# A change to a kernel

A Trainium2 kernel in raw Bass. Each change is traced through the code before it is run; then its result is given, and at the end why.

## The inputs

From the reference program:

~~~python
D_MODEL = 1024
BATCH = 1
SEQ = 512
DEPTH = 1
MIX_W = 1024
CONV_K = 3
CONV_GROUPS = 8
N_HEADS = 16
HEAD_DIM = 64
N_KV = 4
HPG = N_HEADS // N_KV
KV_W = N_KV * HEAD_DIM
L_CMP = 32
STRIDE_CMP = 16
CMP_HIDDEN = 128
L_SEL = 64
N_SEL_BLOCKS = 16
WINDOW = 512
Q_BLOCK = 16
CHUNK = 128
GM_GROUPS = 8
GM_GW = MIX_W // GM_GROUPS
N_BRANCH = 3
EPS = 1e-6
NEG = -1e30
A_OFF = 0
A_COLS = 4 * MIX_W
B_OFF = A_OFF + A_COLS
B_COLS = 2 * MIX_W + 6 * KV_W + 3 * N_HEADS
C_OFF = B_OFF + B_COLS
C_COLS = 3 * MIX_W
G_OFF = C_OFF + C_COLS
G_COLS = N_BRANCH * D_MODEL
IN_COLS = G_OFF + G_COLS
_first_inputs = first_inputs
_narrow_inputs = first_inputs
N_META = 16
BLOCK_Q = 128
SB_HEADS = 4
SP_HEADS = 4
IDX_HEADS = 8
IDX_DIM = 32
TOPK_MAX = 256
DF_HEADS = 4
N_BUCKETS = 32
MAX_DISTANCE = 128
N_BIAS_HEADS = SP_HEADS + DF_HEADS
D_FF = 2816
CONV_WIDTH = 3
NEG_INF = -1e30
SB_W = SB_HEADS * HEAD_DIM
SP_W = SP_HEADS * HEAD_DIM
DF_W = DF_HEADS * 2 * HEAD_DIM
D_IN = sum(SPLITS)
def setup_inputs(seed=0):
    out = dict(first_inputs(seed))
    for name, value in second_inputs(seed + 1).items():
        if name != "x":
            out[name + "_2"] = value
    for name, value in third_inputs(seed + 2).items():
        if name != "x":
            out[name + "_3"] = value
    return out
def setup_inputs(seed=0):
    import zlib
    import numpy as np
    out = dict(_drawn_inputs(seed))
    spreads = {}
    factors = {'lam_k1_2': 4.607,
     'norm_mix_g_3': 2.684,
     'fox_q_norm_g_3': 2.842,
     'fox_k_norm_g_3': 10.315,
     'conv_norm_g_3': 4.849,
     'conv_norm_b_3': 12.338,
     'norm_ffn_g_3': 3.605,
     'ffn_dw_b_3': 2.993}
    for name, (base, spread) in spreads.items():
        noise = np.random.default_rng([zlib.crc32(name.encode()), seed]).standard_normal(out[name].shape)
        drawn = base * np.exp(spread * noise) if base else spread * noise
        out[name] = __import__('jax').numpy.asarray(drawn.astype(out[name].dtype))
    for name, factor in factors.items():
        out[name] = (out[name] * factor).astype(out[name].dtype)
    return out
~~~

## The kernel

This version passes the check below. Parts that the changes do not touch are left out, as marked.

~~~python
import math
from contextlib import ExitStack, contextmanager
import numpy as np
import concourse.bass as bass
from concourse import mybir
F32 = mybir.dt.float32
F32R = mybir.dt.float32r
ALU = mybir.AluOpType
ACT = mybir.ActivationFunctionType
AX_X = mybir.AxisListType.X
P = 128
D = 1024
KT = D // P
S = 512
META = 16
T2 = META + S
HD = 64
# ... lines 18 to 21 left out
MIX = 1024
NH, NKV = 16, 4
# ... lines 24 to 29 left out
HG = 4
# ... lines 31 to 35 left out
LINE = 64
class Chain:
    def __init__(self, eng, done, base=0):
        self.eng, self.done, self.base, self.n = eng, done, base, 0
# ... lines 40 to 52 left out
    def __init__(self, hi, lo):
        self.hi, self.lo = hi, lo
    def tile(self, t, T, rows=P):
        return self.hi[0:rows, t, 0:T], self.lo[0:rows, t, 0:T]
# ... lines 57 to 63 left out
        self.hi_done = nc.alloc_semaphore("weights_hi_done")
        self.lo_done = nc.alloc_semaphore("weights_lo_done")
# ... lines 66 to 71 left out
        at = first + c
# ... lines 73 to 79 left out
        at = first + c
# ... lines 81 to 87 left out
        at = first + c
# ... lines 89 to 97 left out
    for half in range(n):
        cols = slice(half * w, (half + 1) * w)
# ... lines 100 to 105 left out
def home(nc, name, shape, dtype=F32, tight=False):
    size = 4 * math.prod(shape[1:])
    with ExitStack() as ctx:
        tensor = ctx.enter_context(nc.sbuf_tensor(f"{name}_{nc.next_id()}", shape, dtype))
        if 0 < size % LINE <= LINE // 2 and not tight:
            ctx.enter_context(nc.sbuf_tensor(f"gap_{nc.next_id()}", [P, LINE // 8], F32))
        yield tensor
@contextmanager
def phase(nc, run=None):
    sems = [] if run is None else run.sems
    with ExitStack() as ctx:
        def sem(name):
            sems.append(nc.alloc_semaphore(f"{name}_{nc.next_id()}"))
            return sems[-1]
        def sbuf(name, shape, dtype=F32, tight=False):
            return ctx.enter_context(home(nc, name, shape, dtype, tight))
        def psum(name, shape):
            return ctx.enter_context(nc.psum_tensor(f"{name}_{nc.next_id()}", shape, F32))
# ... lines 124 to 129 left out
    def __init__(self, nc, block, sems):
        self.block, self.sems = block, sems
        self.arrived = nc.alloc_semaphore(f"arrived_{nc.next_id()}")
        self.sems.append(self.arrived)
        self.edges, self.dense = 0, None
# ... lines 135 to 139 left out
    def lanes(self, order, lanes, lead=0):
        dense = lanes[0] if isinstance(lanes[0], Dense) else None
# ... lines 142 to 175 left out
        self.dense = dense
# ... lines 177 to 184 left out
    slots, fetches = 0, False
# ... lines 186 to 191 left out
    def dve(self, dve):
        return iter(())
    def pool(self, pool):
        return iter(())
def paced(*spans):
    marks = []
    for lane, (weights, begin, end) in enumerate(spans):
        at, total = 0.0, sum(weights)
# ... lines 200 to 235 left out
class Unit:
    def __init__(self, at, opens, closes, ks, products, act=None, dve=None, store=None, act_after=0, dve_after=0):
        self.at, self.opens, self.closes, self.ks, self.products = at, opens, closes, ks, products
        self.act, self.dve, self.store, self.act_after, self.dve_after = act, dve, store, act_after, dve_after
class Dense(Lane):
    def __init__(self, sem, psum, ws, units, chunks, banks=2, abreast=1, acc=None):
        self.ws, self.units, self.banks, self.abreast = ws, units, banks, abreast
# ... lines 243 to 245 left out
        self.acc = psum("acc", [P, banks, 512]) if acc is None else acc
        self.slots = sum(unit.ks for unit in units) + 1
        self.weights = [1] * self.slots
# ... lines 249 to 306 left out
    def places(self):
        early = self.units[:self.abreast]
        behind = 0 if self.abreast == 1 else 3
        at = sorted((k + (behind if u == self.abreast - 1 else 0), u, k) for u, unit in enumerate(early) for k in range(unit.ks))
# ... lines 311 to 362 left out
def feature_units(ws, at, source, n, w, act=None, dve=None, store=None, ready=None, act_after=0, dve_after=0):
    def unit(half):
        cols = slice(half * w, (half + 1) * w)
# ... lines 366 to 377 left out
def token_units(ws, at, source, tok, act, ready=None):
    nt = (tok + P - 1) // P
    def unit(t):
        rows = min(P, tok - t * P)
        cols = slice(t * P, t * P + rows)
# ... lines 383 to 395 left out
class HeadNorm(Lane):
    def __init__(self, sem, sbuf, psum, k, A, heads, dim, n, w, rows=P, gains=None, sets=1):
        self.k, self.A, self.heads, self.dim, self.n, self.w, self.rows, self.gains = k, A, heads, dim, n, w, rows, gains
# ... lines 399 to 410 left out
        self.slots = 2 * len(heads) + 4
        self.weights = [1] * self.slots
# ... lines 413 to 475 left out
class Part:
    def __init__(self, q, keys, table, values, gate=None, extra=None, penalty=None):
        self.q, self.keys, self.table, self.values = q, keys, table, values
        self.gate, self.extra, self.penalty = gate, extra, penalty
        self.nq, self.nk = q.shape[1], keys.shape[1]
        self.blocks = [(c, min(P, self.nk - c)) for c in range(0, self.nk, P)]
class PairAttend(Lane):
    ITEMS, TURN, WEIGH = 4, 3, 4
    def __init__(self, sem, sbuf, psum, k, groups, wide, longest, tables=None, score_sets=1):
# ... lines 485 to 494 left out
        weights = [1 if joined else 2 for _, _, joined in self.items]
# ... lines 496 to 499 left out
        self.scores_ready, self.max_ready, self.exp_done = sem("scores_ready"), sem("max_ready"), sem("exp_done")
# ... lines 501 to 509 left out
        self.scores = psum("scores", [P, 2 * score_sets, 1024 if wide else 512])
        self.turn = psum("turn", [P, 512])
        self.out_acc = psum("out_acc", [P, 512])
        self.slots = N + self.WEIGH + 1
        self.weights = [item[0].nk for item in self.items] + [P] * (self.WEIGH + 1)
    def two_turns(self, i):
        return self.turns_to[i + 1] - self.turns_to[i] == 2
    def place(self, i, m):
# ... lines 518 to 530 left out
    def pe(self, pe):
        N = len(self.items)
        def scores(i):
# ... lines 534 to 677 left out
class Norm(Lane):
    def __init__(self, sem, sbuf, k, A, source, T, n, w, ready, sums, wide, scale, cut=None, held=None, total=None):
        self.k, self.A, self.source, self.T, self.n, self.w, self.ready = k, A, source, T, n, w, ready
# ... lines 681 to 690 left out
        self.slots = KT + 2
        self.weights = [1] * self.slots
# ... lines 693 to 763 left out
class Scaled(Lane):
    def __init__(self, sem, sbuf, source, gain, scale, halves, T):
        self.source, self.gain, self.scale, self.halves, self.T = source, gain, scale, halves, T
        self.scaled, self.hi_done, self.lo_even, self.lo_odd = sem("scaled"), sem("hi_done"), sem("lo_even"), sem("lo_odd")
        self.lo_first = sem("lo_first")
        self.full = sbuf("full", [P, 4, T])
        self.slots = KT + 1
        self.weights = [1] * self.slots
# ... lines 772 to 798 left out
    def pool(self, pool):
        for t in range(KT):
            if t >= 2 and t % 2 == 0:
                self.rest(pool, t).then_inc(self.lo_even, 1)
            yield
        yield
class Residual(Lane):
    def __init__(self, sem, source, gain, scale, scale_ready, out):
        self.source, self.gain, self.scale, self.scale_ready, self.out = source, gain, scale, scale_ready, out
        self.scaled, self.even, self.odd = sem("scaled"), sem("even"), sem("odd")
        self.slots = KT
        self.weights = [1] * self.slots
# ... lines 811 to 815 left out
    def dve(self, dve):
        self.scale_ready(dve)
        for t in range(KT):
            dve.scalar_tensor_tensor(self.source(t), self.source(t), self.gain(t), self.scale, ALU.mult, ALU.mult).then_inc(self.scaled, 1)
            if t % 2 == 0:
                self.add(dve, t).then_inc(self.even, 1)
            yield
    def pool(self, pool):
        for t in range(KT):
            if t % 2 == 1:
                self.add(pool, t).then_inc(self.odd, 1)
            yield
class Down(Lane):
    def __init__(self, sem, up, ws, source, out):
        self.up, self.ws, self.source, self.out = up, ws, source, out
        self.per = -(-FFT // KT)
        self.first = ws.take(KT * self.per)
        self.added = sem("added")
        self.acc = up.value_acc
        self.slots = KT * self.per + 1
        self.weights = [1] * self.slots
# ... lines 837 to 841 left out
        for i, c, at in self.chunks():
# ... lines 843 to 845 left out
    def pool(self, pool):
        for i, c, at in self.chunks():
            self.ws.rest(pool, self.first, at + AHEAD)
            yield
        yield
    def act(self, act):
        for i, c, at in self.chunks():
# ... lines 853 to 856 left out
        for i, c, at in self.chunks():
# ... lines 858 to 875 left out
        for i, c, at in self.chunks():
# ... lines 877 to 885 left out
class Up(Lane):
    U = 2
    def __init__(self, sem, sbuf, psum, k, ws, h, n, w, conv_w, conv_b, factor, hidden, lead):
        self.k, self.ws, self.h, self.n, self.w, self.conv_w, self.conv_b = k, ws, h, n, w, conv_w, conv_b
# ... lines 890 to 898 left out
        self.slots = FFT
        self.weights = [1] * self.slots
# ... lines 901 to 909 left out
    def pool(self, pool):
        for i in range(FFT):
            for c in (2 * i, 2 * i + 1)[i == 0:]:
                self.ws.rest(pool, self.first, c + AHEAD)
            pool.wait_ge(self.step_done, i + 1)
            pool.tensor_tensor(self.hidden.lo[:, i, :], self.full[:, i % self.U], self.hidden.hi[:, i, :].bitcast(F32), ALU.subtract
                               ).then_inc(self.rest_done, 1)
            yield
# ... lines 918 to 963 left out
def feed_forward(nc, run, k, A, ws, conv_w, conv_b, h, x, n, w, scale, lead, next_norm=None):
# ... lines 965 to 979 left out
class Opening(Lane):
    RING = 8
    def __init__(self, sem, sbuf, psum, k, A, ws, b, const, out, w):
        self.k, self.A, self.ws, self.b, self.const, self.out, self.w = k, A, ws, b, const, out, w
# ... lines 984 to 988 left out
        self.inverted, self.spread, self.scaled, self.hi_done = sem("inverted"), sem("spread"), sem("scaled"), sem("hi_done")
# ... lines 990 to 999 left out
        self.slots = 2 * KT + 4
        self.weights = [1] * self.slots
    def x(self, t):
        return self.b.x[:, t, META:T2]
    def tile(self, i):
        return (i + KT) % (2 * KT) if i < 2 * KT else i
# ... lines 1006 to 1016 left out
    def sp(self, sp):
# ... lines 1018 to 1020 left out
        for part in range(2):
            tiles = slice(part * KT // 2, (part + 1) * KT // 2)
            sp.dma_start(self.b.x[:, tiles, META:T2], self.A["x"][:, tiles, :]).then_inc(self.x_loaded[part], 16)
# ... lines 1024 to 1035 left out
    def act(self, act):
# ... lines 1037 to 1057 left out
        for t in range(KT):
            act.wait_ge(self.scaled, t + 1)
# ... lines 1060 to 1104 left out
    def dve(self, dve):
# ... lines 1106 to 1126 left out
        for t in range(KT):
# ... lines 1128 to 1131 left out
            dve.scalar_tensor_tensor(self.full[:, t % 4, :], self.x(t), ada[:, KT + t:KT + t + 1], self.wide[:, 0:self.w],
                                     ALU.mult, ALU.mult).then_inc(self.scaled, 1)
# ... lines 1134 to 1139 left out
class GateScale(Lane):
    def __init__(self, sem, opening):
        self.opening, self.gate_done = opening, sem("gate_done")
        self.slots = KT + 2
        self.weights = [1] * self.slots
# ... lines 1145 to 1160 left out
class Rests(Lane):
    def __init__(self, sem, tiles, ready):
        self.tiles, self.wait, self.done = tiles, ready, sem("done")
        self.slots = len(tiles)
        self.weights = [1] * self.slots
    def pool(self, pool):
        for i, (full, hi, lo) in enumerate(self.tiles):
            self.wait(pool, i)
            pool.tensor_tensor(lo, full, hi.bitcast(F32), ALU.subtract).then_inc(self.done, 1)
            yield
# ... lines 1171 to 1211 left out
class Compress(Lane):
    fetches = True
    def __init__(self, sem, sbuf, psum, k, A, kv, k_cmp, v_cmp):
        self.k, self.A, self.kv, self.k_cmp, self.v_cmp = k, A, kv, k_cmp, v_cmp
# ... lines 1216 to 1224 left out
        self.acc = psum("acc", [P, 2, 512])
        self.pos_acc = psum("pos_acc", [P, 512])
        self.out = psum("out", [P, 2, 512])
        self.slots = 14
        self.weights = [1] * self.slots
# ... lines 1230 to 1257 left out
    def dve(self, dve):
# ... lines 1259 to 1271 left out
        dve.tensor_copy(self.v_cmp[0:N_CMP, :], self.out[0:N_CMP, 1, 0:NKV * HD]).then_inc(self.copied, 1)
# ... lines 1273 to 1275 left out
        rows = self.by_row[:, a]
# ... lines 1277 to 1291 left out
class Distances(Lane):
    slots, weights, fetches = 2, [1, 1], True
    def __init__(self, sem, k, A, distance, distance_cmp, gates, build, ready):
        self.k, self.A, self.distance, self.distance_cmp, self.gates, self.build, self.ready = k, A, distance, distance_cmp, gates, build, ready
        self.loaded, self.hidden, self.built = sem("loaded"), sem("hidden"), sem("built")
# ... lines 1297 to 1300 left out
    def pool(self, pool):
        pool.wait_ge(self.loaded, 32)
        self.build(pool, 0).then_inc(self.built, 1)
        yield
    def dve(self, dve):
        yield
        self.ready(dve)
        first = self.gates[:, 0, 0:3 * NH:3]
        dve.tensor_scalar(first, first, self.k.sees_cmp, None, ALU.mult).then_inc(self.hidden, 1)
        yield
class SiluCut(Lane):
    def __init__(self, sem, o, z, out):
        self.o, self.z, self.out = o, z, out
        self.opened, self.full_done, self.hi_done, self.lo_even, self.lo_odd = (
            sem("opened"), sem("full_done"), sem("hi_done"), sem("lo_even"), sem("lo_odd"))
        self.slots = KT + 2
        self.weights = [1] * self.slots
    def act(self, act):
        for t in range(KT + 1):
            if t < KT:
                act.activation(self.z[:, t, :], self.z[:, t, :], ACT.Silu).then_inc(self.opened, 1)
            if t >= 1:
                act.wait_ge(self.full_done, t)
                act.activation(self.out.hi[:, t - 1, :], self.o[:, t - 1, :], ACT.Copy).then_inc(self.hi_done, 1)
            yield
    def dve(self, dve):
        for t in range(KT + 2):
            if t < KT:
                dve.wait_ge(self.opened, t + 1)
                dve.tensor_tensor(self.o[:, t, :], self.o[:, t, :], self.z[:, t, :], ALU.mult).then_inc(self.full_done, 1)
            if t >= 2 and t % 2 == 1:
                dve.wait_ge(self.hi_done, t - 1)
                dve.tensor_tensor(self.out.lo[:, t - 2, :], self.o[:, t - 2, :], self.out.hi[:, t - 2, :].bitcast(F32), ALU.subtract).then_inc(self.lo_odd, 1)
            yield
    def pool(self, pool):
        for t in range(KT + 2):
            if t >= 2 and t % 2 == 0:
                pool.wait_ge(self.hi_done, t - 1)
                pool.tensor_tensor(self.out.lo[:, t - 2, :], self.o[:, t - 2, :], self.out.hi[:, t - 2, :].bitcast(F32), ALU.subtract).then_inc(self.lo_even, 1)
            yield
# ... lines 1341 to 1345 left out
def gated_units(ws, at, h, source, gate, merged, opens, link, ready):
    def open_gate(i):
        return lambda act, piece, acc: act.activation(gate[:, i % 2, :], acc, ACT.Sigmoid)
    def combine(i):
        def into(dve, piece, acc):
            if opens:
                return dve.tensor_tensor(merged[:, i, :], gate[:, i % 2, :], acc, ALU.mult)
            dve.tensor_tensor(gate[:, i % 2, :], gate[:, i % 2, :], acc, ALU.mult).then_inc(link, 1)
            dve.wait_ge(link, i + 1)
            return dve.tensor_tensor(merged[:, i, :], merged[:, i, :], gate[:, i % 2, :], ALU.add)
        return into
    units = feature_units(ws, at, h, 1, S, act=open_gate(0)) + feature_units(ws, at + 1, h, 1, S, act=open_gate(1))
# ... lines 1358 to 1363 left out
def sparse_mixer(nc, run, k, A, ws, b, const, halves, h, branch, merged):
# ... lines 1365 to 1367 left out
    with ExitStack() as ctx:
# ... lines 1369 to 1393 left out
        v_tok = sbuf("v_tok", [P, S // P, 2 * NKV * HD])
# ... lines 1395 to 1425 left out
        with phase(nc, run) as (sem, sbuf_of, psum):
# ... lines 1427 to 1444 left out
            dense = Dense(sem, psum, ws, [unit for i in range(KT) for unit in feature_units(ws, i, h, 1, S, act=keep(i))], KT)
# ... lines 1446 to 1457 left out
class Mix(Lane):
    fetches = True
    def __init__(self, sem, sbuf, psum, A, v_tok, ready):
        self.A, self.v_tok, self.ready, self.chunks = A, v_tok, ready, S // P
# ... lines 1462 to 1469 left out
        self.acc = psum("acc", [P, 2, self.chunks, P])
        self.slots = 1 + 2 * self.chunks + KT + 1
        self.weights = [0.1] + [1] * self.chunks + [2] * self.chunks + [1] * (KT + 1)
# ... lines 1473 to 1480 left out
    def pool(self, pool):
        yield
        pool.wait_ge(self.loaded, 64)
        pool.affine_select(self.w_s[:, :, :], self.w_s[:, :, :], pattern=[[0, KT], [1, P]], compare_op=ALU.is_ge, fill=0.0, base=0,
                           channel_multiplier=-1).then_inc(self.masked, 1)
        yield
# ... lines 1487 to 1528 left out
class Gated(Lane):
    def __init__(self, sem, tiles, factor, ready):
        self.tiles, self.factor, self.ready = tiles, factor, ready
        self.done = sem("done")
        self.slots = KT
        self.weights = [1] * self.slots
    def dve(self, dve):
        for i in range(KT):
            self.ready(dve, i)
            tile, factor = self.tiles[:, i, :], self.factor(i)
            if len(factor.shape) == 3:
                tile = tile.rearrange("p (n i) -> p n i", i=P)
            dve.tensor_tensor(tile, tile, factor, ALU.mult).then_inc(self.done, 1)
            yield
def gmlp_mixer(nc, run, k, A, ws, h, y):
    chunks, pairs = S // P, MIX // (2 * P)
    with phase(nc, run) as (sem, sbuf, psum):
        v_tok = sbuf("v_tok", [P, chunks, MIX])
# ... lines 1547 to 1552 left out
        def gate(i):
            def into(act, piece, acc):
                if i >= 2:
                    act.wait_ge(gated.done, i - 1)
                return act.activation(opened[:, i % 2, :], acc, ACT.Silu)
            return into
        units = [unit for p in range(pairs) for unit in token_units(ws, 2 * p, h, S, values(p))]
# ... lines 1560 to 1562 left out
        dense = Dense(sem, psum, ws, units, 2 * pairs + 2 * KT)
        dense.weights = [0.5] * (values_of * KT) + [1] * (dense.slots - values_of * KT)
        mix = Mix(sem, sbuf, psum, A, v_tok, lambda dve, t: dense.wait_unit(dve, values_of - chunks + t))
# ... lines 1566 to 1578 left out
def first_block(nc, k, A, ws, b, const):
    n, w = 1, S
    x = tiles_of(b.x, n, w, META)
    with run_of(nc) as run, ExitStack() as ctx:
# ... lines 1583 to 1587 left out
        with ExitStack() as branch:
# ... lines 1589 to 1598 left out
            with phase(nc, run) as (sem, sbuf, psum):
# ... lines 1600 to 1603 left out
                units += [unit for i in range(KT) for unit in feature_units(ws, 2 * KT + i, lambda t: out.tile(t, S), 1, S, act=keep_tile(merged, i),
# ... lines 1605 to 1613 left out
                after = Norm(sem, sbuf, k, A, tiles_of(b.x, N2, W2), T2, N2, W2, added.ready, psum("sums", [P, 512]), psum("wide", [P, N2, 512]), b.scale[:, :])
                lanes = [dense, cut, norm, added, after]
# ... lines 1616 to 1620 left out
                run.lanes(order + [3, 4] * KT + [4] * 2, lanes, 2 * KT)
SB_Q, SP_Q, DF_Q, QM2 = 0, 2, 4, 8
SB_K, IX_Q, IX_K = 0, 2, 4
SP_K, DF_K, FM2 = 0, 2, 6
SB_V, SP_V, DF_V, TM2 = 0, 256, 512, 1024
N2, W2 = 2, T2 // 2
OUT = META - 4
T_OUT = T2 - OUT
W_OUT = T_OUT // N2
QT2 = (T2 + P - 1) // P
ROWS2 = [min(P, T2 - t * P) for t in range(QT2)]
# ... lines 1632 to 1641 stand in the diff
        self.U = len(self.units)
        self.of_unit = [[i for i, step in enumerate(self.steps) if step[0] == u] for u in range(self.U)] + [[]]
        self.spans_to = [sum(len(self.spans(v)) for v in range(u)) for u in range(self.U + 1)]
        self.steps_to = [sum(len(self.of_unit[v]) for v in range(u)) for u in range(self.U + 1)]
        self.cum_of = {half: [n for n in range(1, len(kbs) - 1) if len(kbs) < QT2 or n >= 2] for half, kbs in self.kbs.items()}
        self.cums_to = [sum(len(self.cum_of[half]) for _, half in self.units[:u]) for u in range(self.U + 1)]
        self.loaded, self.hidden = sem("loaded"), sem("hidden")
        self.scores_ready, self.masked_done, self.abs_done = sem("scores_ready"), sem("masked_done"), sem("abs_done")
# ... lines 1650 to 1653 left out
        self.before = sbuf("before", list(A["before"].shape))
        self.hide = sbuf("hide", list(A["before"].shape))
        self.masked = sbuf("masked", [P, 2, QT2, W2])
        self.log_part = sbuf("log_part", [P, 2, QT2, W2])
        self.soft = sbuf("soft", [P, QT2, W2], tight=True)
        self.cum = sbuf("cum", [P, 2, W2])
        self.scores = psum("scores", [P, 2, 512])
# ... lines 1661 to 1663 left out
        self.slots = len(self.of_unit[0]) + 1 + sum(n + 2 for n in self.long) + 1
        self.weights = [1] * self.slots
    def window(self, half, kb):
        c = half * W2 - kb * P + 256
        return slice(c, c + W2)
    def spans(self, u):
        steps = len(self.kbs[self.units[u][1]])
        out = [(P, slice(0, min(steps, QT2 - 1)))]
        if steps == QT2:
            out.append((ROWS2[QT2 - 1], slice(QT2 - 1, QT2)))
        return out
    def sp(self, sp):
        sp.dma_start(self.before[:, :], self.A["before"]).then_inc(self.loaded, 16)
        yield
# ... lines 1678 to 1688 stand in the diff
            n = blocks.index(kb)
            pe.wait_ge(self.soft_done, i + 1)
            if i >= 1:
                pe.wait_ge(self.exponent_ready, i)
            if n - 1 in self.cum_of[half]:
                pe.wait_ge(self.cum_done, self.cums_to[u] + 1 + self.cum_of[half].index(n - 1))
                above = [(P, self.cum[:, n % 2, :])]
            else:
                above = [(ROWS2[kb], self.soft[0:ROWS2[kb], kb, :]) for kb in blocks[:n]]
            for j, (rows, part) in enumerate(above):
                pe.matmul(self.sums[0:r, 0:W2], self.k.ones[0:rows, 0:r], part, start=j == 0, stop=False)
            pe.matmul(self.sums[0:r, 0:W2], self.k.later[0:r, 0:r], self.soft[0:r, kb, :], start=not above, stop=True).then_inc(self.sums_ready, 1)
        def weigh(u):
            head, half = self.units[u]
            base = (head % 2) * HD
# ... lines 1704 to 1706 left out
            for i in self.of_unit[u]:
                kb = self.steps[i][3]
                last = pe.matmul(self.out[base:base + HD, 0:W2], self.v_tok[0:ROWS2[kb], kb, SB_V + head * HD:SB_V + (head + 1) * HD],
                                 self.masked[0:ROWS2[kb], u % 2, kb, :], start=i == self.of_unit[u][0], stop=i == self.of_unit[u][-1])
# ... lines 1711 to 1754 left out
    def act(self, act):
        scale = HD ** -0.5
        def size(i):
            u, head, half, kb = self.steps[i]
            r = ROWS2[kb]
            act.wait_ge(self.scores_ready, i + 1)
# ... lines 1761 to 1764 left out
            act.activation(self.log_part[0:r, u % 2, kb, :], self.scores[0:r, i % 2, 0:W2], ACT.Abs, scale=scale).then_inc(self.abs_done, 1)
# ... lines 1766 to 1780 left out
        def copy_out(u):
# ... lines 1782 to 1784 left out
            act.activation(self.qm[rows, SB_Q + head // 2, half * W2:(half + 1) * W2], self.out[rows, 0:W2], ACT.Copy).then_inc(self.out_copied, 1)
# ... lines 1786 to 1807 left out
    def dve(self, dve):
        scale = HD ** -0.5
        def mask(i):
            u, head, half, kb = self.steps[i]
# ... lines 1812 to 1817 left out
        def soften(u):
# ... lines 1819 to 1826 left out
            for i in self.of_unit[u]:
                _, head, half, kb = self.steps[i]
# ... lines 1829 to 1831 left out
        def exponent(i):
            u, head, half, kb = self.steps[i]
# ... lines 1834 to 1855 left out
class TopKeys(Lane):
    def __init__(self, sem, sbuf, psum, k, fm, penalty):
        self.k, self.fm, self.penalty = k, fm, penalty
# ... lines 1859 to 1870 left out
        self.scores = sbuf("scores", [P, 2, T2 + 8])
        self.tops = sbuf("tops", [P, 2, 8])
        self.dots = psum("dots", [P, 2, 512])
        self.weights = [1]
        for blocks in self.pairs:
            self.weights += [2] * (len(self.jobs_of(blocks)) // 2) + [1] + [4] * self.rounds + [1]
        self.slots = len(self.weights)
# ... lines 1878 to 1901 left out
    def act(self, act):
        act.wait_ge(self.weights_turned, 1)
        full = QT2 - 1
        act.activation(self.w_tok[:, 0:full, :], self.dots[:, 0, 0:full * 8].rearrange("p (t j) -> p t j", j=8), ACT.Copy).then_inc(self.weights_copied, 1)
        act.activation(self.w_tok[0:ROWS2[full], full, :], self.dots[0:ROWS2[full], 0, full * 8:QT2 * 8], ACT.Copy).then_inc(self.weights_copied, 1)
        for copy in range(1, 4):
            act.activation(self.fm[copy * 32:copy * 32 + 32, IX_K, :], self.fm[0:32, IX_K, :], ACT.Copy).then_inc(self.spread, 1)
        yield
        for number, blocks in enumerate(self.pairs):
            for i in self.jobs_of(blocks):
# ... lines 1912 to 1915 left out
                act.activation(self.relu[0:ROWS2[t], i % 2, 0:e - c], self.dots[0:ROWS2[t], i % 2, 0:e - c], ACT.Relu).then_inc(self.relu_done, 1)
# ... lines 1917 to 1966 left out
class BiasTables(Lane):
    fetches = True
    def __init__(self, sem, sbuf, psum, k, A, scratch, copies, table, neg_lam, q_sp, q_df, subln):
        self.k, self.A, self.scratch, self.copies, self.table = k, A, scratch, copies, table
# ... lines 1971 to 1974 left out
        self.scaled, self.lam_ready, self.lam_summed, self.lam_exp, self.lam_done = (
            sem("scaled"), sem("lam_ready"), sem("lam_summed"), sem("lam_exp"), sem("lam_done"))
# ... lines 1977 to 2013 left out
    def act(self, act):
# ... lines 2015 to 2017 left out
        for i, (a, e) in enumerate(self.row_parts):
            act.wait_ge(self.rows_ready, i + 1)
            act.activation(self.bias_rows[:, a:e], self.turn[0:8, i, 0:e - a], ACT.Copy).then_inc(self.rows_copied, 1)
        yield
    def pool(self, pool):
        for _ in range(self.slots - 1):
            yield
        pool.wait_ge(self.table_in, 16)
        yield
    def dve(self, dve):
        lam = self.k.col("lam")
        dve.tensor_tensor(self.prod[:, :], lam[:, 0:2], lam[:, 2:4], ALU.mult).then_inc(self.lam_ready, 1)
        dve.tensor_scalar(self.q_sp, self.k.col("q_norm_sp"), Q_SCALE, None, ALU.mult).then_inc(self.scaled, 1)
        dve.tensor_scalar(self.q_df, self.k.col("q_norm_df"), Q_SCALE, None, ALU.mult).then_inc(self.scaled, 1)
        dve.tensor_scalar(self.subln, self.k.col("subln_df"), 1.0 - LAM_INIT, None, ALU.mult).then_inc(self.scaled, 1)
# ... lines 2033 to 2038 left out
class GateStore:
    def __init__(self, sem, sbuf, gates, first, n, w, ring=2, tiles=None):
        self.gates, self.first, self.n, self.w, self.ring = gates, first, n, w, ring
        self.stored = [sem(f"stored{i}") for i in range(ring)]
        self.tiles = sbuf("gate_tiles", [P, ring, n * w]) if tiles is None else tiles
        self.chunks = 0
# ... lines 2045 to 2059 left out
class StoredGates(Lane):
    def __init__(self, store):
        self.store = store
        self.slots, self.weights = 1, [1]
# ... lines 2064 to 2066 left out
class Cut(Lane):
    def __init__(self, sem, tiles, pool_every=3):
        self.tiles, self.pool_every = tiles, pool_every
        self.hi_done, self.lo_dve, self.lo_pool = sem("hi_done"), sem("lo_dve"), sem("lo_pool")
        self.slots = len(tiles) + 1
        self.weights = [1] * self.slots
    def act(self, act):
        for full, hi, lo, wait in self.tiles:
            if wait is not None:
                wait(act)
            act.activation(hi, full, ACT.Copy).then_inc(self.hi_done, 1)
# ... lines 2078 to 2084 left out
    def dve(self, dve):
        yield
        for i, (full, hi, lo, _) in enumerate(self.tiles):
            if i % self.pool_every < self.pool_every - 1:
                dve.wait_ge(self.hi_done, i + 1)
                dve.tensor_tensor(lo, full, hi.bitcast(F32), ALU.subtract).then_inc(self.lo_dve, 1)
            yield
    def pool(self, pool):
        yield
        for i, (full, hi, lo, _) in enumerate(self.tiles):
            if i % self.pool_every == self.pool_every - 1:
                pool.wait_ge(self.hi_done, i + 1)
                pool.tensor_tensor(lo, full, hi.bitcast(F32), ALU.subtract).then_inc(self.lo_pool, 1)
            yield
class FirstGates(Lane):
    fetches = True
    def __init__(self, sem, k, gate, gates, bias_at):
        self.k, self.gate, self.gates, self.bias_at = k, gate, gates, bias_at
        self.gate_in = [sem(f"gate_in{i}") for i in range(3)]
        self.opened = sem("opened")
# ... lines 2105 to 2119 left out
class Merge(Lane):
    def __init__(self, sem, sbuf, psum, ws, begun, source, spans, out, n, w, late):
# ... lines 2122 to 2181 left out
    def act(self, act):
        def cut(i):
            act.wait_ge(self.full_done, (i + 1) * self.n)
            act.activation(self.out.hi[:, i, :], self.full[:, i % 2], ACT.Copy).then_inc(self.hi_done, 1)
# ... lines 2186 to 2224 left out
def second_attention(nc, run, k, A, ws, halves, x, gain, scale, qm, small, scratch, h_out, gates):
    n, w = N2, W2
    h = lambda t: halves.tile(t, T2)
    with ExitStack() as ctx:
        def keep(name, shape):
            return ctx.enter_context(home(nc, name, shape))
        fm = keep("fm", [P, FM2, T2])
        v_tok = keep("v_tok", [P, QT2, TM2])
        penalty = keep("penalty", [P, QT2 - 1, T2])
        def values(at):
            return lambda act, t, rows, acc: act.activation(v_tok[0:rows, t, at:at + 2 * P], acc, ACT.Copy)
        def tile(dest, i):
# ... lines 2237 to 2251 stand in the diff
                    units += token_units(ws, 1 + 2 * p, h, T2, values(at))
                units += feature_units(ws, 7, h, n, w, act=tile(fm, SP_K + 1))
                for i in range(4):
                    units += feature_units(ws, 8 + i, h, n, w, act=tile(qm, DF_Q + i))
# ... lines 2256 to 2262 stand in the diff
        queries, tiles = tiles_of(qm, n, w), tiles_of(fm, n, w)
        with phase(nc, run) as (sem, sbuf, psum):
            store = GateStore(sem, sbuf, gates, 0, N2, W_OUT)
            units = [unit for c in range(GATES_A) for unit in store.units(ws, c, h_out)]
            dense = Dense(sem, psum, ws, units, GATES_A)
            bias = BiasTables(sem, sbuf, psum, k, A, scratch["bias_rows"], scratch["bias_copies"], table, *(small[:, i:i + 1] for i in range(4)))
            norm = HeadNorm(sem, sbuf, psum, k, A, [(queries(SP_Q + i), small[:, 1:2]) for i in range(2)] + [(tiles(SP_K + i), k.col("k_norm_sp")) for i in range(2)]
                            + [(queries(DF_Q + i), small[:, 2:3]) for i in range(4)] + [(tiles(DF_K + i), k.col("k_norm_df")) for i in range(4)],
                            HD, n, w, gains=(bias.scaled, 2))
            run.lanes(paced((dense.weights, 0, 1), (norm.weights, 0, 1), (bias.weights, 0, 1), ([1], 1, 1)), [dense, norm, bias, StoredGates(store)], 2 * KT)
        groups = []
        for t in range(QT2):
            nq, nk = ROWS2[t], min((t + 1) * P, T2)
            cols = slice(t * P, t * P + nq)
            def sparse(head):
                rows = slice((head % 2) * HD, (head % 2) * HD + HD)
                return Part(qm[rows, SP_Q + head // 2, cols], fm[rows, SP_K + head // 2, 0:nk], table[0:nq, head, OFF - t * P:OFF - t * P + nk],
                            [v_tok[0:ROWS2[b], b, SP_V + head * HD:SP_V + (head + 1) * HD] for b in range(t + 1)],
                            penalty=penalty[0:nq, t - 1, 0:nk] if t >= 1 else None)
            def differential(head, m):
                rows = slice(m * HD, (m + 1) * HD)
                return Part(qm[rows, DF_Q + head, cols], fm[rows, DF_K + head, 0:nk], table[0:nq, 4 + head, OFF - t * P:OFF - t * P + nk],
                            [v_tok[0:ROWS2[b], b, DF_V + head * P:DF_V + (head + 1) * P] for b in range(t + 1)],
                            gate=small[0:nq, 0:1] if m == 1 else None)
            for pair in range(2):
                groups.append(([(sparse(2 * pair), sparse(2 * pair + 1), False)], qm[:, SP_Q + pair, cols]))
            for head in range(4):
                groups.append(([(differential(head, 0), differential(head, 1), True)], qm[:, DF_Q + head, cols]))
        with phase(nc, run) as (sem, sbuf, psum):
# ... lines 2292 to 2294 left out
            attention = PairAttend(sem, sbuf, psum, k, groups, True, T2)
            run.lanes(paced((dense.weights, ahead(dense, 2 * KT), 1), (attention.weights, 0, 1), ([1], 1, 1)), [dense, attention, StoredGates(store)], 2 * KT)
GATES_A, GATES_B, GATES_C = 6, 14, 3
def second_block(nc, k, A, ws, b, scratch):
# ... lines 2299 to 2302 left out
    with run_of(nc) as run, ExitStack() as ctx:
# ... lines 2304 to 2307 left out
        inner = ctx.enter_context(ExitStack())
        qm = inner.enter_context(home(nc, "qm", [P, QM2, T2], F32))
# ... lines 2310 to 2314 left out
        with phase(nc, run) as (sem, sbuf, psum):
# ... lines 2316 to 2318 left out
            scaled = HeadNorm(sem, sbuf, psum, k, A, [(queries(DF_Q + head), small[:, 3:4]) for head in range(4)], P, n, w, sets=2)
            cut = Cut(sem, [(qm[:, t, OUT:], *cuts.tile(t, T_OUT), (lambda act, t=t: act.wait_ge(scaled.done, t - DF_Q + 1)) if t >= DF_Q else None) for t in range(KT)])
# ... lines 2321 to 2327 left out
        lead = ctx.enter_context(nc.psum_tensor(f"lead_{nc.next_id()}", [P, 2, 512], F32))
        with phase(nc, run) as (sem, sbuf, psum):
# ... lines 2330 to 2337 left out
            def add(i):
                def into(dve, half, acc):
                    part = b.x[:, i, OUT + half * W_OUT:OUT + (half + 1) * W_OUT]
                    return dve.tensor_tensor(part, part, acc, ALU.add)
# ... lines 2342 to 2348 left out
            scaled = Norm(sem, sbuf, k, A, tiles_of(b.x, N2, W_OUT, OUT), T_OUT, N2, W_OUT, tile_done, merged.acc[:, 0, 0, :], merged.acc[:, 0, 1:3, :],
# ... lines 2350 to 2375 left out
FQ, FK, FF, FOX_TILES = 0, 3, 6, 7
# ... lines 2377 to 2380 left out
CONV_TILES = 2
GATES_D, GATES_E, GATES_F = 12, 4, 7
class Conv(Lane):
    def __init__(self, sem, sbuf, k, source, gate, out, ready, pace):
        self.k, self.source, self.gate, self.out, self.ready, self.pace = k, source, gate, out, ready, pace
        self.back = CONV_W - 1
        self.padded, self.conv_done = sem("padded"), sem("conv_done")
        self.pad = sbuf("pad", [P, CONV_TILES, self.back + S])
        self.slots = 1 + CONV_W
        self.weights = [1] * self.slots
# ... lines 2391 to 2408 left out
class Decays(Lane):
    fetches = True
    def __init__(self, sem, sbuf, A, hf, sums, ready):
        self.A, self.hf, self.sums, self.ready = A, hf, sums, ready
        self.loaded, self.link, self.log_done = sem("loaded"), sem("link"), sem("log_done")
        self.logs_done, self.key_done, self.summed = sem("logs_done"), sem("key_done"), sem("summed")
        self.resets = sbuf("resets", [P, S])
        self.slots = 5 + HG
        self.weights = [1] * self.slots
# ... lines 2418 to 2447 left out
class Hgrn(Lane):
    fetches = True
    def __init__(self, sem, sbuf, psum, k, A, hq, hf, sums, v_tok):
# ... lines 2451 to 2534 left out
    def act(self, act):
        NL = len(LEVELS)
        def copy_out(head):
            act.wait_ge(self.out_ready, head + 1)
            act.activation(self.hq[0:HG_V, head, :], self.out[0:HG_V, :], ACT.Copy).then_inc(self.out_copied, 1)
        for head in range(HG):
# ... lines 2541 to 2547 left out
            for l in range(NL):
# ... lines 2549 to 2553 left out
                act.activation(self.decay[:, i % 2, :], self.apart[:, i % 2, :], ACT.Exp).then_inc(self.decay_done, 1)
                if l == 1 and head >= 1:
                    copy_out(head - 1)
                if l == 3:
# ... lines 2558 to 2560 left out
                    act.activation(self.kd_tok[:, :, :], self.turn_acc[:, :, :], ACT.Copy).then_inc(self.turned_copied, 1)
# ... lines 2562 to 2650 left out
class ConvNorm(Lane):
    def __init__(self, sem, sbuf, psum, k, conv):
        self.k, self.conv = k, conv
        self.summed, self.centred, self.squared, self.var_ready = sem("summed"), sem("centred"), sem("squared"), sem("var_ready")
        self.root_done, self.inverted, self.scaled, self.done = sem("root_done"), sem("inverted"), sem("scaled"), sem("done")
        self.square = sbuf("square", [P, CONV_TILES, S])
        self.scale = sbuf("scale", [P, 2, S])
        self.acc = psum("acc", [P, 2, S])
        self.slots = 8
        self.weights = [1] * self.slots
# ... lines 2661 to 2672 left out
    def act(self, act):
# ... lines 2674 to 2685 left out
        for t in range(CONV_TILES):
            act.wait_ge(self.scaled, t + 1)
            act.activation(self.conv[:, t, :], self.conv[:, t, :], ACT.Silu, bias=self.k.one("dw_ln_b", t)).then_inc(self.done, 1)
        yield
    def dve(self, dve):
# ... lines 2691 to 2706 left out
        for t in range(CONV_TILES):
            dve.scalar_tensor_tensor(self.conv[:, t, :], self.conv[:, t, :], self.k.one("dw_ln_g", t), self.scale[:, 0, :], ALU.mult, ALU.mult
                                     ).then_inc(self.scaled, 1)
        yield
class ForgetSums(Lane):
    fetches = True
    def __init__(self, sem, sbuf, k, A, ff, sums, rows, gain):
        self.k, self.A, self.ff, self.sums, self.rows, self.gain = k, A, ff, sums, rows, gain
        self.loaded, self.ones_done, self.scaled, self.minus_done = sem("loaded"), sem("ones_done"), sem("scaled"), sem("minus_done")
        self.link, self.log_done, self.soft_done, self.done = sem("link"), sem("log_done"), sem("soft_done"), sem("done")
        self.a = sbuf("a", [P, 2, S])
        self.ones = sbuf("ones", [P, S])
        self.slots = 5
        self.weights = [1] * self.slots
# ... lines 2721 to 2736 left out
    def dve(self, dve):
        dve.tensor_scalar(self.gain, self.k.col("fox_q_norm"), Q_SCALE, None, ALU.mult).then_inc(self.scaled, 1)
# ... lines 2739 to 2751 left out
class GateHeads(Lane):
    def __init__(self, sem, heads, gates, ready):
        self.heads, self.gates, self.ready = heads, gates, ready
        self.gated = sem("gated")
        self.slots = HG
        self.weights = [1] * self.slots
    def dve(self, dve):
        for head in range(HG):
            self.ready(dve, head)
            out = self.heads[0:HG_V, head, :]
            dve.tensor_tensor(out, out, self.gates[0:HG_V, head, :], ALU.mult).then_inc(self.gated, 1)
            yield
class PackedMerge(Lane):
    fetches = True
    def __init__(self, sem, psum, k, ws, gates, bias_at, source, spans, gate, full, out, w, late):
# ... lines 2767 to 2797 left out
    def pool(self, pool):
        for i, j, b in self.blocks():
            if b % KT == 1:
                self.ws.rest(pool, self.first, b // KT + AHEAD)
            if j == 5 and i >= 1:
                self.rest(pool, i - 1)
            yield
        self.rest(pool, KT - 1)
        yield
# ... lines 2807 to 2828 left out
    def act(self, act):
# ... lines 2830 to 2835 left out
        def cut(i):
            act.wait_ge(self.full_done, i + 1)
            act.activation(self.out.hi[:, i, :], self.full[:, i % 2], ACT.Copy).then_inc(self.hi_done, 1)
# ... lines 2839 to 2873 left out
def third_mixer(nc, run, block, k, A, ws, b, x, halves, gates):
# ... lines 2875 to 2878 left out
    with ExitStack() as ctx:
# ... lines 2880 to 2885 left out
        v_tok = view((HG + CONV_TILES + FOX_TILES) * S, TILES3, TM3)
        ring, full = held[:, 0:9 * S].rearrange("p (i b s) -> p i b s", i=3, b=3), view(9 * S, 2, S)
        def tile(dest, i):
            return lambda act, half, acc: act.activation(dest[:, i, :], acc, ACT.Copy)
# ... lines 2890 to 2893 left out
        with ExitStack() as inner:
            hf = keep("hf", [P, HG, S], inner)
            sums = keep("sums", [P, HG, S], inner)
            with phase(nc, run) as (sem, sbuf, psum):
                value, gate = sbuf("value", [P, CONV_TILES, S]), sbuf("gate", [P, CONV_TILES, S])
                scaled = Scaled(sem, sbuf, x, lambda t: k.vec[:, mix + t:mix + t + 1], b.scale[:, 0:S], halves, S)
# ... lines 2900 to 2916 left out
            with phase(nc, run) as (sem, sbuf, psum):
# ... lines 2918 to 2920 left out
                heads = Hgrn(sem, sbuf, psum, k, A, hq, hf, sums, v_tok)
# ... lines 2922 to 2964 left out
        lead = block.enter_context(nc.psum_tensor(f"lead_{nc.next_id()}", [P, 2, 512], F32))
        with phase(nc, run) as (sem, sbuf, psum):
# ... lines 2967 to 2974 left out
            def add(i):
                def into(dve, half, acc):
                    part = b.x[:, i, META:META + S]
                    return dve.tensor_tensor(part, part, acc, ALU.add)
# ... lines 2979 to 2982 left out
            scaled = Norm(sem, sbuf, k, A, x, S, 1, S, dense.wait_unit, merged.acc[:, 0, 0, :], merged.acc[:, 0, 1:2, :], b.scale[:, 0:S],
# ... lines 2984 to 3017 left out
class Consts:
    def __init__(self, vec, places):
        self.vec, self.places = vec, places
# ... lines 3021 to 3028 left out
class Buffers:
    def __init__(self, x, scale):
        self.x, self.scale = x, scale
def build(nc, A, out, vec_places, const_places, scratch):
    with ExitStack() as ctx:
        def sbuf(name, shape):
            return ctx.enter_context(nc.sbuf_tensor(name, shape, F32))
# ... lines 3036 to 3055 left out
        def _(sp):
            sp.dma_start(out, b.x[:, :, META:T2]).then_inc(stored, 16)
# ... lines 3058 to 3135 left out
def pack(named):
    places, parts, at = {}, [], 0
# ... lines 3138 to 3184 left out
    A["w_cmp2"] = np.stack([np.concatenate([v[n][0]] * 2, axis=1) for n in ("w_ck2", "w_cv2")], axis=1)
    A["w_s_t"], A["b_s"] = v["w_s"][0].transpose(2, 0, 1), v["b_s"]
    A["ln_g"], A["ln_b"] = v["ln_g"], v["ln_b"]
    A["stream"] = stream_of(tiles + lay_out_second(v, A) + lay_out_third(v, A))
    return {name: np.ascontiguousarray(a) for name, a in A.items()}, vec_places, const_places
def kernel(**inputs):
# ... lines 3191 to 3197 stand in the diff
               "bias_copies": nc.dram_tensor("bias_copies", (8, P, TAB + P - 1), F32, kind="Internal").ap(),
               "gates": nc.dram_tensor("gates", (3 * KT, P, T2), F32, kind="Internal").ap()}
    build(nc, A, out, vec_places, const_places, scratch)
    r = run_bass_kernel_spmd(nc, [{f"in_{name}": a for name, a in arrays.items()}], core_ids=[0])
    return r.results[0]["out"].transpose(1, 0, 2).reshape(D, S).T.reshape(1, S, D)
~~~

## The check

Each version is built for the chip and then run in the instruction-level simulator with its race detector on. The run must end, and the outputs must be finite and agree with the reference within bounds. A version can fail by a data race, a semaphore race, a deadlock, NaN or inf, wrong values, a read of memory that it has not written, or a refusal by the build. The simulator fills memory that was never written with NaN and refuses most reads of bytes that still belong to an earlier tile. The race detector takes semaphore waits and drains, with what follows from them, as order. Queue order serves between TensorE's matmuls and transposes, except in the row-tile case below; on another engine it does not order a compute instruction's write after an earlier compute instruction's read, whatever the distance. It also counts as data races, when nothing orders them, two engines on one PSUM bank and 32-partition quadrant, reads included; two matmuls from different row tiles of one tiling mode into one bank and quadrant; and two Pool instructions in which different Q7 cores both read or both write the same 16 partitions, the cores being counted from each operand's start partition. A wait on an engine's compute instruction covers its earlier compute instructions. Most reads of SBUF or PSUM bytes last written under another tensor's name are refused, padding included.

## Change 1, to the kernel above

~~~diff
--- before.py
+++ after.py
@@ -1632,10 +1632,18 @@
 REPLACED = -3e38
 PAD = -2e30
 EXP_LN = "natural_log_exp_and_others"
+class Blank(Lane):
+    def __init__(self, sem, places):
+        self.places, self.blanked = places, sem("blanked")
+        self.slots, self.weights = 1, [1]
+    def dve(self, dve):
+        for place in self.places:
+            dve.memset(place, 0.0).then_inc(self.blanked, 1)
+        yield
 class Stick(Lane):
     fetches = True
-    def __init__(self, sem, sbuf, psum, k, A, qm, fm, v_tok):
-        self.k, self.A, self.qm, self.fm, self.v_tok = k, A, qm, fm, v_tok
+    def __init__(self, sem, sbuf, psum, k, A, qm, fm, v_tok, alone):
+        self.k, self.A, self.qm, self.fm, self.v_tok, self.alone = k, A, qm, fm, v_tok, alone
         self.units = [(head, half) for head in range(4) for half in range(N2)]
         self.kbs = {half: [kb for kb in reversed(range(QT2)) if kb * P < (half + 1) * W2] for half in range(N2)}
         self.steps = [(u, head, half, kb) for u, (head, half) in enumerate(self.units) for kb in self.kbs[half]]
@@ -1678,11 +1686,10 @@
     def pe(self, pe):
         def score(i):
             u, head, half, kb = self.steps[i]
-            rows = slice((head % 2) * HD, (head % 2) * HD + HD)
             if i >= 2:
                 pe.wait_ge(self.masked_done, i - 1)
-            pe.matmul(self.scores[0:ROWS2[kb], i % 2, 0:W2], self.fm[rows, SB_K + head // 2, kb * P:kb * P + ROWS2[kb]],
-                      self.qm[rows, SB_Q + head // 2, half * W2:(half + 1) * W2], start=True, stop=True).then_inc(self.scores_ready, 1)
+            pe.matmul(self.scores[0:ROWS2[kb], i % 2, 0:W2], self.fm[:, SB_K + head // 2, kb * P:kb * P + ROWS2[kb]],
+                      self.alone[:, head, half * W2:(half + 1) * W2], start=True, stop=True).then_inc(self.scores_ready, 1)
         def add_up(i):
             u, head, half, kb = self.steps[i]
             r, blocks = ROWS2[kb], self.kbs[half]
@@ -2237,15 +2244,23 @@
             return lambda act, half, acc: act.activation(dest[:, i, half * w:(half + 1) * w], acc, ACT.Copy)
         with ExitStack() as inner:
             early = inner.enter_context(home(nc, "early", [P, IX_K + 1, T2], F32))
+            alone = inner.enter_context(home(nc, "alone", [P, 4, T2], F32))
+            def heads_apart(i):
+                def into(act, half, acc):
+                    cols = slice(half * w, (half + 1) * w)
+                    act.activation(alone[0:HD, 2 * i, cols], acc[0:HD], ACT.Copy)
+                    return act.activation(alone[HD:P, 2 * i + 1, cols], acc[HD:P], ACT.Copy)
+                return into
             with phase(nc, run) as (sem, sbuf, psum):
                 scaled = Scaled(sem, sbuf, x, gain, scale, halves, T2)
                 units = token_units(ws, 0, h, T2, values(SB_V), ready=scaled.ready)
                 for i in range(SP_Q + 2):
-                    units += feature_units(ws, 2 + i, h, n, w, act=tile(qm, i))
+                    units += feature_units(ws, 2 + i, h, n, w, act=heads_apart(i) if i < SP_Q else tile(qm, i))
                 for i in range(IX_K + 1):
                     units += feature_units(ws, 4 + SP_Q + i, h, n, w, act=tile(early, i))
                 dense = Dense(sem, psum, ws, units, 5 + SP_Q + IX_K, abreast=2)
-                run.lanes([1] * scaled.slots + [0] * dense.slots, [dense, scaled])
+                apart = Blank(sem, [alone[HD:P, 0:3:2, :], alone[0:HD, 1:4:2, :]])
+                run.lanes([1] * scaled.slots + [0] * dense.slots + [2], [dense, scaled, apart])
             with phase(nc, run) as (sem, sbuf, psum):
                 units = feature_units(ws, 0, h, n, w, act=tile(fm, SP_K))
                 for p, at in enumerate((SP_V, DF_V, DF_V + 2 * P)):
@@ -2256,7 +2271,7 @@
                 for i in range(4):
                     units += feature_units(ws, 12 + i, h, n, w, act=tile(fm, DF_K + i))
                 dense = Dense(sem, psum, ws, units, 16)
-                stick = Stick(sem, sbuf, psum, k, A, qm, early, v_tok)
+                stick = Stick(sem, sbuf, psum, k, A, qm, early, v_tok, alone)
                 top = TopKeys(sem, sbuf, psum, k, early, penalty)
                 run.lanes(paced((dense.weights, 0, 1), (stick.weights, 0, 1), (top.weights, 0, 1)), [dense, stick, top], 2 * KT)
         table = keep("table", [P, 8, TAB])
@@ -3191,7 +3206,7 @@
     import concourse.bacc as bacc
     from concourse.bass_utils import run_bass_kernel_spmd
     arrays, vec_places, const_places = lay_out(inputs)
-    nc = bacc.Bacc("TRN2", target_bir_lowering=False, num_devices=1)
+    nc = bacc.Bacc("TRN2", target_bir_lowering=False, num_devices=1, dynamic_dma_scratch_size=8192)
     A = {name: nc.dram_tensor(f"in_{name}", a.shape, mybir.dt.from_np(a.dtype), kind="ExternalInput").ap() for name, a in arrays.items()}
     out = nc.dram_tensor("out", (P, KT, S), F32, kind="ExternalOutput").ap()
     scratch = {"bias_rows": nc.dram_tensor("bias_rows", (8, TAB + P - 1), F32, kind="Internal").ap(),
~~~

### Trace

1. The hunks in order.
 - `Blank` is a new lane: DVE memsets over a list of places, semaphore `blanked`, one slot.
 - `Stick.__init__` gains `alone`.
 - `Stick.pe.score` loses `rows`; stationary becomes all 128 rows of `fm[:, SB_K + head // 2, ...]`, moving becomes `alone[:, head, ...]`.
 - `second_attention` gets `alone` [P, 4, T2] F32 and `heads_apart`. Query tiles 0 and 1 go to `alone` instead of `qm`. `Blank` joins as lane 2 and the order list gains one `2`.
 - `Stick(...)` passes `alone`.
 - `bacc.Bacc` gets `dynamic_dma_scratch_size=8192`.

2. Is every byte of `alone` written before the first score reads it? META=16, S=512, so T2=528 and w=264. For i=0, `heads_apart` writes `alone[0:HD, 0, cols]` and `alone[HD:P, 1, cols]`; for i=1 it writes heads 2 and 3. Halves 0 and 1 give columns 0:264 and 264:528. `Blank` writes `alone[HD:P, 0:3:2, :]`, which is heads 0 and 2 on partitions 64 to 127, and `alone[0:HD, 1:4:2, :]`, which is heads 1 and 3 on partitions 0 to 63. The union is 4 heads by 128 partitions by 528 columns. No region is written twice, so ACT and DVE need no order between them there. Coverage is complete.

3. Is the product the same? Head 0 formerly used rows 0:64 of `fm` tile 0 with rows 0:64 of `qm` tile 0. It now sums rows 0:128, where `alone[64:128, 0]` is 0.0, so the added terms are K times zero. Head 1 has zeros on 0:64 and its query on 64:128, the half that the old `rows` chose. Head 3, half 1 reads tile `SB_K + 1` and `alone[:, 3, 264:528]`, again matching. The extra rows of `early` must be finite: `tile(early, i)` writes all 128 partitions of tiles 0 to 4, and SB_K=0 uses tiles 0 and 1. No NaN times zero arises.

4. Does the two-instruction evacuation release its PSUM bank too early? `heads_apart.into` issues the first activation without an increment and returns the second, on which the caller can attach its increment as it does for `tile(...)`. Both run on ACT. The check says that a wait on an engine's compute instruction covers its earlier compute instructions, and the Trainium skill's PSUM page describes the ScalarE queue as strict FIFO. So PE's reuse of the bank, gated on the second, also covers the first read. Outputs and inputs start at partitions 0 or 64 with 64 lanes, F32 to F32, legal for ACT. `acc[0:HD]` leaves the column dimension whole, [64, 264], equal to the destination shape.

5. Does PE in the next phase read `alone` before the DVE memsets land? Nothing waits on `blanked`, and `score` holds no wait for i=0 and i=1. The memsets belong to the earlier `run.lanes` call, and Stick's matmuls to the next call. `early`, written by ACT in the first call, was already read by PE in the second without a wait in `score`; the crossing is the run's `arrived` semaphore with `self.edges`. The body of `lanes` is left out, so whether DVE's arrival follows its last lane instruction is not printed. The printed design is one crossing for the phase's engines. The `2 * KT` lead is an argument for the dense lane, not for Stick. No printed line leaves the memsets outside it.

6. Are the lane counts consistent? `Blank.slots` is 1 and the order holds one `2`. Its `dve` generator issues both memsets and then yields once. Other engines use `Lane` defaults, of which `dve` and `pool` print as empty iterators. On DVE the memsets follow all of the `scaled` work, since `[1] * scaled.slots` comes first; they wait on nothing, so no cycle forms. `blanked` reaches 2 with no waiter, so no ambiguous wait exists.

7. What loses its writer? `qm[:, 0:2, :]` is no longer written by the first phase. Stick's `copy_out` writes `qm[rows, SB_Q + head // 2, half * W2:(half + 1) * W2]` for four heads and two halves: both 64-row halves of tiles 0 and 1, all 528 columns. The later `Cut` over `qm[:, t, OUT:]` reads those. `queries(SP_Q + i)` begins at tile 2, and TopKeys takes `early`. The only printed early reader of tiles 0 and 1 was `score`, now moved to `alone`. So no unwritten `qm` read appears.

8. Row tiles and banks in `score`: heads formerly alternated between 64-row tiles; now every score has 128 rows, or one row tile. The output stays `self.scores[0:ROWS2[kb], i % 2, 0:W2]`. At i=0 and 1 no wait applies, with separate banks; at i=2, `masked_done` >= 1 frees bank 0; at the last step the same distance of two holds. 264 columns fit one 512-column bank. `ROWS2` ends at 16, still a legal stationary width. No collision is added.

9. Space: `alone` takes 4*528*4 = 8448 bytes per partition. 8448 is 132*64, so `home` adds no gap. The Trainium skill's SBUF page gives a 16 KiB descriptor scratch per partition; 8192 leaves 8192 bytes more for tensors. The net growth is 256 bytes while `inner` is open. Weight-ring and constant sizes are left out, so the total cannot be formed. Does the smaller scratch overflow? The printed transfers are issued as `sp.dma_start`, and that page ties the carveout to SWDGE; HWDGE has no SBUF descriptor ring. Pool work printed is `tensor_tensor`, `affine_select` and `rest`. No printed line uses the scratch.

10. Memset operands: F32 [64, 2, 528], partition starts 64 and 0, SBUF, DVE; legal. ACT and DVE write different partitions, so their neighbours on the queues need no new wait.

11. Weighing: no certain fault emerges. The riskiest new access is Stick's first read of the zeroed half of `alone`, closed by the phase crossing through `arrived`, whose details are unprinted; next is the net 256 bytes. The forecast is that the version runs, with the same scores as before.

Verdict before the run: it passes the check (chance of passing: 82 in 100).

### Result

The version passed the check. It also gave the right result on a Trainium2 chip.

## Why change 1 passed

A near version failed with a data race:

~~~text
RaceCondition: Serialization hazard (Pool instruction with Q7 core 4 writing SBUF partitions 64-79 then Pool instruction with Q7 core 0 writing SBUF partitions 64-79): the earlier instruction is Pool instruction #228 and engine Pool is only synchronized with Pool instructions through #226 when the current instruction issues; two Q7 cores both reading, or both writing, the same 16 SBUF partitions at the same time can corrupt data and hang the Pool engine (seen on trn2 hardware). Make the Pool engine wait for the earlier instruction's completion before it issues the current one.
Earlier instruction:
[cut]
~~~

From that version to this one:

~~~diff
--- before.py
+++ after.py
@@ -1637,7 +1637,7 @@
         self.places, self.blanked = places, sem("blanked")
         self.slots, self.weights = 1, [1]
-    def pool(self, pool):
+    def dve(self, dve):
         for place in self.places:
-            pool.memset(place, 0.0).then_inc(self.blanked, 1)
+            dve.memset(place, 0.0).then_inc(self.blanked, 1)
         yield
 class Stick(Lane):
~~~

The easiest place to break is the zeroing of the unused halves: `Blank` clears `alone[HD:P, 0:3:2, :]`, which starts at partition 64, beside other full-width work in the same phase. What keeps it right is `def dve(self, dve):` with `dve.memset(place, 0.0)`. The message states the rule: two Pool instructions in which different Q7 cores write the same 16 partitions must be separated by a wait. The check adds that cores count from each operand's start partition.

In the near version the memset was on Pool, so its core 0 wrote partitions 64-79. An earlier Pool instruction, #228, wrote 64-79 with core 4, as an operand starting at partition 0 does; Pool was synchronized only through #226. The message, cut as printed, does not name the pair's lines. The later one is the first memset: of the two memsets it alone starts at partition 64, and moving them off Pool removed the fault. Likely #228 is a `rest` on Pool in that phase, from `Scaled` or the dense lane, whose bodies are left out. The two memsets alone do not clash: they cover 64-127 and 0-63.

On the Vector engine no Q7 core takes part, so that hazard is absent. The bytes stay complete: `heads_apart` fills the half that each head owns and `Blank` the other, with no byte written twice.

The trace in hindsight. Steps 2, 3 and 6 carry the pass: full coverage, zero extra terms, and memsets that wait on nothing. No step asks why the memsets sit on the Vector engine, which is what the near version turns on; step 10 only finds the operands legal there.

Step 10 is false in "ACT and DVE write different partitions": over the four heads both engines write partitions 0-63 and 64-127. The bytes differ because the head index differs, as step 2 had it. Step 9's list of the printed Pool work is also too short: `self.build(pool, 0)` and `self.add(pool, t)` are printed too, with their bodies left out.

Step 5 rested on the left-out body of `lanes`, and step 4 on the left-out attachment of the increment. The passing run settles both for the simulator, together with the space total that step 9 could not form; the chip run gave the right result.

To carry over. When a change adds a memset on a slice that starts at partition 64, check which engine issues it: on Pool the Q7 cores count from that start, so a nearby Pool write that starts at partition 0 and reaches past partition 63 covers the same partitions with different cores, and a wait or an explicit drain must lie between.
